# A change to a kernel

A Trainium2 kernel in Tile for eight cores. Each change is traced through the code before it is run; then its result is given, and at the end why.

## The inputs

From the reference program:

~~~python
D_MODEL = 2048
BATCH = 1
SEQ = 256
DEPTH = 1
CHUNK = 64
D_MIX = D_MODEL
D_ATTN = D_MIX // 2
D_POOL = D_MIX - D_ATTN
HEAD_DIM = 128
N_HEADS = D_ATTN // HEAD_DIM
POOL_WINDOWS = (2, 4, 8, 16)
N_POOL_GROUPS = len(POOL_WINDOWS)
POOL_GROUP_DIM = D_POOL // N_POOL_GROUPS
D_FF = ((8 * D_MODEL // 3 + 127) // 128) * 128
Q_BLOCK = 128
N_MOD = 9
D_IN_PROJ = 3 * D_ATTN + N_HEADS + D_POOL
EPS = 1e-6
kernel_name = "hybrid_fox_pool_macaron_block"
_drawn_inputs = setup_float32
def setup_float32(seed: int = 0) -> dict:
    key = jax.random.key(0)
    ks = jax.random.split(key, 20)
    L = DEPTH
    return {
        "x": _nrm(ks[0], (BATCH, SEQ, D_MODEL), 1.0),
        "c": _nrm(ks[1], (BATCH, D_MODEL), 1.0),
        "w_ada": _nrm(ks[2], (L, D_MODEL, N_MOD * D_MODEL), 0.5 * D_MODEL ** -0.5),
        "b_ada": _nrm(ks[3], (L, N_MOD * D_MODEL), 0.02),
        "ffn1_norm_g": 1.0 + _nrm(ks[4], (L, D_MODEL), 0.05),
        "ffn1_w_in": _nrm(ks[5], (L, D_MODEL, 2 * D_FF), D_MODEL ** -0.5),
        "ffn1_w_out": _nrm(ks[6], (L, D_FF, D_MODEL), D_FF ** -0.5),
        "mix_norm_g": 1.0 + _nrm(ks[7], (L, D_MODEL), 0.05),
        "w_in": _nrm(ks[8], (L, D_MODEL, D_IN_PROJ), D_MODEL ** -0.5),
        "b_forget": jax.random.uniform(ks[9], (L, N_HEADS), jnp.float32, 1.0, 4.0),
        "q_norm_g": 1.0 + _nrm(ks[10], (L, HEAD_DIM), 0.05),
        "k_norm_g": 1.0 + _nrm(ks[11], (L, HEAD_DIM), 0.05),
        "pool_w": _nrm(ks[12], (L, N_POOL_GROUPS, POOL_GROUP_DIM, POOL_GROUP_DIM), POOL_GROUP_DIM ** -0.5),
        "pool_scale": 1.0 + _nrm(ks[13], (L, D_POOL), 0.1),
        "w_out": _nrm(ks[14], (L, D_MIX, D_MODEL), D_MIX ** -0.5),
        "ffn2_norm_g": 1.0 + _nrm(ks[15], (L, D_MODEL), 0.05),
        "ffn2_w_in": _nrm(ks[16], (L, D_MODEL, 2 * D_FF), D_MODEL ** -0.5),
        "ffn2_w_out": _nrm(ks[17], (L, D_FF, D_MODEL), D_FF ** -0.5),
        "final_norm_g": 1.0 + _nrm(ks[18], (D_MODEL,), 0.05),
    }
def setup_float32(seed=0):
    import zlib
    import numpy as np
    out = dict(_drawn_inputs(seed))
    spreads = {}
    factors = {'b_ada': 2.884,
     'ffn1_norm_g': 7.48,
     'mix_norm_g': 5.109,
     'q_norm_g': 8.0,
     'k_norm_g': 8.0,
     'pool_scale': 2.864,
     'ffn2_norm_g': 7.303}
    for name, (base, spread) in spreads.items():
        noise = np.random.default_rng([zlib.crc32(name.encode()), seed]).standard_normal(out[name].shape)
        drawn = base * np.exp(spread * noise) if base else spread * noise
        out[name] = __import__('jax').numpy.asarray(drawn.astype(out[name].dtype))
    for name, factor in factors.items():
        out[name] = (out[name] * factor).astype(out[name].dtype)
    return out
def setup_inputs():
    return {k: jnp.asarray(v).astype(jnp.bfloat16) for k, v in setup_float32(0).items()}
~~~

## The kernel

This version passes the check below.

~~~python
import concourse.bass as bass
from concourse import mybir
BF = mybir.dt.bfloat16
F32 = mybir.dt.float32
I32 = mybir.dt.int32
AF = mybir.ActivationFunctionType
ALU = mybir.AluOpType
AX = mybir.AxisListType
GROUPS = [list(range(8))]
FF = 688
EPS = 1e-6
NEG = -1.0e30
KT = [(0, 115), (115, 115), (230, 115), (345, 115), (460, 114), (574, 114)]
CB = [(0, 256), (256, 256), (512, 176)]
AG_GROUPS = [[0, 1], [2], [3, 4], [5], [6, 7], [8]]
def input_shard_spec():
    a = ("core_a", "core_b", "hbm")
    return {
        "c": (None, a),
        "w_ada": (None, a, None),
        "ffn1_w_out": (None, a, None),
        "ffn2_w_out": (None, a, None),
        "b_forget": (None, a),
    }
def kernel(tc, ins, outs):
    nc = tc.nc
    out = outs[0]
    V, A, T, P = nc.vector, nc.scalar, nc.tensor, nc.gpsimd
    pid = nc.sync.partition_id()
    grp = pid // 2
    vpid = nc.vector.partition_id()
    vgrp = vpid // 2
    def mm(o, l, r, start, stop):
        return T.matmul(o, l, r, start=start, stop=stop)
    with tc.sbuf_pool(name="const", bufs=1) as cp, tc.sbuf_pool(
        name="wts", bufs=1
    ) as wp, tc.sbuf_pool(name="act", bufs=1) as ap_, tc.psum_pool(
        name="ps", bufs=1
    ) as pp:
        def bank(i, shape=(128, 512), dt=F32, name="bk"):
            return pp.tile(list(shape), dt, name=f"{name}{i}", tag=f"b{i}", bufs=1)
        gall = cp.tile([36, 9, 512], BF, name="gall")
        gath = [gall[:, g[0] : g[-1] + 1, :] for g in AG_GROUPS]
        wfall = cp.tile([128, 8, 2, 8], BF, name="wfall")
        rs = [cp.tile([128, 2048], BF, name=f"rs{h}") for h in range(2)]
        hz = [cp.tile([128, 128, 16], BF, name=f"hz{h}") for h in range(2)]
        ofull = [hz[h][:].rearrange("p t k -> p (t k)").rearrange("p (r f) -> p r f", r=8) for h in range(2)]
        shared = [gall[:], wfall[:]] + [t[:] for t in rs + hz]
        coll = tc.collective(replica_groups=GROUPS, shared_outs=shared, sems=29)
        cc = coll.__enter__()
        nsem = [0]
        def send(dst, src, acquire=None, **pat):
            sem = cc.sems[nsem[0]]
            nsem[0] += 1
            inc = cc.remote_dma_broadcast_einops(dst, src, remote_sem=sem, **pat)
            cc.wait_inc(sem, inc, acquire=[acquire if acquire is not None else dst])
        man = tc.manual_schedule()
        man.__enter__()
        wdmas = []
        small = []
        def sync_after(d, inst, why):
            tc.add_manual_dep(
                d.ins,
                inst.ins.name,
                mybir.DependencyInfo(mybir.DependencyClass.Sync, mybir.DependencyReason.DATA),
                reason=why,
            )
        def wdma(o, i, rate=330.0, hold=None):
            d = nc.sync.dma_start(out=o, in_=i)
            n = 2
            for v in o.shape:
                n *= v
            ahead, j = 0.0, len(wdmas) - 1
            while j >= 0 and ahead < 2.4:
                ahead += wdmas[j][1]
                j -= 1
            if j >= 0:
                sync_after(d, wdmas[j][0], "queue depth")
            if hold is not None:
                sync_after(d, hold, "an exchange goes first")
            wdmas.append((d, n / rate / 1e3))
            if small and (len(wdmas) <= 8 or len(wdmas) > 30):
                nc.sync.dma_start(**small.pop(0))
            return d
        xin, zns = [], []
        def load_x(h):
            t = wp.tile([128, 2048], BF, name=f"x{h}", tag="wo", bufs=6)
            zns.append(wp.tile([128, 2048], BF, name=f"zn{h}", tag="wo", bufs=6))
            for q in range(1 + h):
                n = 2048 // (1 + h)
                nc.sync.dma_start(
                    out=t[:, q * n : q * n + n],
                    in_=ins["x"][0, h * 128 : h * 128 + 128, q * n : q * n + n],
                )
            xin.append(t)
        ada_src = ins["w_ada"][0].rearrange("(k p) n -> p k n", p=128)
        ada_w = {}
        def load_ada(c, hold=None):
            t = wp.tile([128, 2, 2048], BF, name="ada", bufs=3)
            for q in range(4):
                wdma(
                    t[:, :, q * 512 : q * 512 + 512],
                    ada_src[:, :, c * 2048 + q * 512 : c * 2048 + q * 512 + 512],
                    hold=None if q else hold,
                )
            ada_w[c] = t
        def load_win(name, hold=None, at=1):
            src = ins[name][0].rearrange("(k p) (two n) -> p k two n", p=128, two=2)
            ts = []
            for k in range(16):
                t = wp.tile([128, 2, FF], BF, name="win", bufs=16)
                for a in range(2):
                    wdma(t[:, a, :], src[:, k, a, bass.ds(pid * FF, FF)], hold=hold if k == at and a == 0 else None)
                ts.append(t)
            return ts
        def load_wo(name, hold=None):
            src = ins[name][0]
            ts = []
            for i, (o, n) in enumerate(KT):
                t = wp.tile([128, 2048], BF, name="wo", bufs=6)
                for q in range(2):
                    wdma(
                        t[0:n, q * 1024 : q * 1024 + 1024],
                        src[o : o + n, q * 1024 : q * 1024 + 1024],
                        hold=None if i or q else hold,
                    )
                ts.append(t)
            return ts
        cv = cp.tile([2, 128], BF, name="cv")
        A.dma_start(out=cv[:], in_=ins["c"][0, :].rearrange("(k p) -> k p", p=128))
        load_x(0)
        wf = cp.tile([128, 2, 8], BF, name="wf")
        small.append(
            dict(
                out=wf[:],
                in_=ins["w_in"][0, bass.ds(pid * 256, 256), 3072:3080].rearrange("(k p) n -> p k n", p=128),
            )
        )
        vecs = cp.tile([51, 128], BF, name="vecs")
        for i, n in enumerate(["ffn1_norm_g", "mix_norm_g", "ffn2_norm_g"]):
            small.append(dict(out=vecs[i * 16 : i * 16 + 16, :], in_=ins[n][0, :].rearrange("(k p) -> k p", p=128)))
        bsrc = ins["b_ada"][0, :].rearrange("(c a f) -> a c f", c=9, a=4)
        small.append(dict(out=gall[32:36, :, :], in_=bsrc[:, :, :]))
        small.append(dict(out=vecs[48:49, :], in_=ins["q_norm_g"][0:1, :]))
        small.append(dict(out=vecs[49:50, :], in_=ins["k_norm_g"][0:1, :]))
        small.append(dict(out=vecs[50:51, :], in_=ins["pool_scale"][0:1, bass.ds(pid * 128, 128)]))
        load_ada(0)
        load_ada(1)
        load_x(1)
        xo = ap_.tile([128, 2048], BF, name="y", bufs=2)
        small.append(
            dict(
                out=xo[0:32, :],
                in_=ins["x"][0].rearrange("(h r) d -> h r d", h=2)[:, bass.ds(pid * 16, 16), :],
            )
        )
        bfg = cp.tile([128, 1], BF, name="bfg")
        small.append(dict(out=bfg[:], in_=ins["b_forget"][0:1, 0:1].to_broadcast([128, 1])))
        gfin = cp.tile([128, 256], BF, name="gfin")
        vi = cp.tile([128, 128], F32, name="vi")
        P.iota(vi[:], [[1, 128]], base=0, channel_multiplier=-1, allow_small_or_imprecise_dtypes=True)
        ri = cp.tile([36, 1], I32, name="ri")
        P.iota(ri[:], [[0, 1]], base=0, channel_multiplier=1)
        fi = cp.tile([128, 128], F32, name="fi")
        P.iota(fi[:], [[1, 128]], base=1, channel_multiplier=0, allow_small_or_imprecise_dtypes=True)
        vm = cp.tile([128, 128], I32, name="vm")
        P.iota(vm[:], [[1, 128]], base=128, channel_multiplier=-1)
        bi = cp.tile([128, 128], F32, name="bi")
        P.iota(bi[:], [[1, 8], [0, 16]], base=0, channel_multiplier=0, allow_small_or_imprecise_dtypes=True)
        ident = cp.tile([128, 128], BF, name="ident")
        V.tensor_scalar(ident[:], vi[:], 0.0, None, op0=ALU.is_equal)
        rif = cp.tile([36, 1], F32, name="rif")
        V.tensor_scalar(ri[:], ri[:], 3, None, op0=ALU.bitwise_and)
        V.tensor_copy(rif[:], ri[:])
        sel4 = cp.tile([36, 4], BF, name="sel4")
        V.tensor_scalar(sel4[:], fi[0:36, 0:4], -1.0, rif[:, 0:1], op0=ALU.add, op1=ALU.is_equal)
        epsb = cp.tile([128, 1], F32, name="epsb")
        V.memset(epsb[:], EPS)
        mhalf = cp.tile([128, 16], F32, name="mhalf")
        V.memset(mhalf[:], -0.5)
        def rsqrt_n(dst, src, n):
            m = ap_.tile([128, 2], F32, name="msm", bufs=2)
            w = src.shape[1]
            V.tensor_scalar(m[:, 0:w], src, n * EPS, None, op0=ALU.add)
            P.tensor_tensor(dst, m[:, 0:w], mhalf[:, 0:w], op=ALU.pow)
        zT = [None, None]
        ssx = cp.tile([128, 2, 4], F32, name="ssx")
        def prep_x(h):
            ss = ssx[:, h, :]
            zn, x = zns[h], xin[h]
            if h:
                A.activation(zn[:], x[:], AF.Square, accum_out=ss[:, 2:3])
                rsqrt_n(ss[:, 3:4], ss[:, 2:3], 2048)
                return
            A.activation(zn[:, 0:1024], x[:, 0:1024], AF.Square, accum_out=ss[:, 0:1])
            V.scalar_tensor_tensor(
                zn[:, 1024:2048], x[:, 1024:2048], 1.0, x[:, 1024:2048],
                op0=ALU.mult, op1=ALU.mult, accum_out=ss[:, 1:2],
            )
            V.tensor_add(ss[:, 2:3], ss[:, 0:1], ss[:, 1:2])
            rsqrt_n(ss[:, 3:4], ss[:, 2:3], 2048)
            scale_x(0)
        def scale_x(h):
            for g in range(2):
                c = slice(g * 1024, g * 1024 + 1024)
                V.tensor_scalar(zns[h][:, c], xin[h][:, c], ssx[:, h, 3:4], 2048.0**0.5, op0=ALU.mult, op1=ALU.mult)
        wz = cp.tile([128, 512], BF, name="wz")
        V.memset(wz[:], 0.5)
        def warm(n, b):
            pw = bank(b, name="warm")
            for _ in range(n):
                mm(pw[:], ident[:], wz[:], True, True)
        def prep_T(h, banks):
            ts = [bank(b, (128, 8, 128), BF, "zT") for b in banks]
            for k in range(16):
                T.transpose(ts[k % 2][:, k // 2, :], zns[h][:, k * 128 : k * 128 + 128], ident[:])
            zT[h] = ts
        pc = bank(5, (128, 2), BF, "pc")
        T.transpose(pc[:], cv[:], ident[0:2, 0:2])
        cact = cp.tile([128, 2], F32, name="cact")
        A.activation(cact[:], pc[:], AF.Silu)
        cb = cp.tile([128, 2, 32], BF, name="cb")
        A.activation(cb[:], cact[:].unsqueeze(2).to_broadcast([128, 2, 32]), AF.Copy)
        warm(8, 2)
        prep_x(0)
        prep_T(0, (6, 7))
        parts = {}
        chunk_of = {c: (i, j) for i, g in enumerate(AG_GROUPS) for j, c in enumerate(g)}
        def ada_mm(c, b, later=False):
            i, j = chunk_of[c]
            if j == 0:
                parts[i] = cp.tile([128, 2, 512], BF, name="part", bufs=2)
            pa = bank(b, name="pa")
            for k in range(2):
                for a in range(4):
                    last = T.matmul(
                        pa[32 * a : 32 * a + 32, :],
                        cb[:, k, :],
                        ada_w[c][:, k, a * 512 : a * 512 + 512],
                        start=k == 0,
                        stop=k == 1,
                        tile_position=(0, 32 * a),
                    )
            def finish(eng=A):
                if eng is A:
                    d = A.activation(parts[i][:, j, :], pa[:], AF.Copy)
                else:
                    d = V.tensor_copy(parts[i][:, j, :], pa[:])
                if j == len(AG_GROUPS[i]) - 1:
                    send(
                        gath[i][0:32, :, :].rearrange("p c f -> p (c f)"),
                        parts[i][0:128:32, 0 : j + 1, :].rearrange("p c f -> p (c f)"),
                        acquire=gath[i][0:32, :, :],
                        repeat="R a f -> S (R a) f",
                    )
                return d
            if later:
                return finish
            d = finish(V if c == 0 else A)
            return d if c > 1 else last
        ada_mm(0, 0)
        warm(3, 2)
        last = ada_mm(1, 1)
        send(
            wfall[:].rearrange("p r k n -> p r (k n)"),
            wf[:].rearrange("p k n -> p (k n)"),
            acquire=wfall[:],
            repeat="R p f -> S p R f",
        )
        win1 = load_win("ffn1_w_in", hold=last)
        pv = bank(5, (128, 51), BF, "pv")
        T.transpose(pv[:], vecs[:], ident[0:51, 0:51])
        gcol = cp.tile([128, 51], F32, name="gcol")
        V.tensor_copy(gcol[:], pv[:])
        prep_x(1)
        modc = cp.tile([128, 9, 16], F32, name="modc")
        def mods(i, b):
            g = AG_GROUPS[i]
            pm = bank(b, (128, 3, 16), F32, "pm")
            for j, c in enumerate(g):
                for q in range(4):
                    mm(pm[:, j, q:16:4], gath[i][:, j, q * 128 : q * 128 + 128], sel4[:], True, True)
            for j, c in enumerate(g):
                if c % 3 == 0:
                    V.tensor_copy(modc[:, c, :], pm[:, j, :])
                elif c % 3 == 1:
                    s = c // 3
                    V.scalar_tensor_tensor(
                        modc[:, c, :], pm[:, j, :], 1.0, gcol[:, s * 16 : s * 16 + 16],
                        op0=ALU.add, op1=ALU.mult,
                    )
                else:
                    V.tensor_scalar(modc[:, c, :], pm[:, j, :], 1.0 if c == 5 else 0.5, None, op0=ALU.mult)
        warm(8, 0)
        mods(0, 2)
        h1 = [hz[h][:].rearrange("p t k -> p (t k)").rearrange("p (k t) -> p k t", k=16) for h in range(2)]
        def modulate(h):
            for k in range(16):
                src = zT[h][k % 2][:, k // 2, :]
                if k % 2 == 0:
                    V.tensor_scalar(
                        h1[h][:, k, :], src, modc[:, 1, k : k + 1], modc[:, 0, k : k + 1],
                        op0=ALU.mult, op1=ALU.add,
                    )
                else:
                    A.activation(
                        h1[h][:, k, :], src, AF.Identity,
                        scale=modc[:, 1, k : k + 1], bias=modc[:, 0, k : k + 1],
                    )
        modulate(0)
        scale_x(1)
        wo1 = load_wo("ffn1_w_out")
        load_ada(2)
        x32 = cp.tile([128, 2, 16, 16], F32, name="x32")
        def own_x(b):
            px = bank(b, (128, 16, 32), BF, "px")
            for k in range(16):
                T.transpose(px[:, k, :], xo[0:32, k * 128 : k * 128 + 128], ident[0:32, 0:32])
            V.tensor_copy(x32[:], px[:].rearrange("p k (h t) -> p h t k", h=2))
        def ffn_in(pw, lhs, w, k):
            for (o, n), p in zip(CB, pw):
                mm(p[:, 0 : 2 * n], lhs(k), w[k][:, :, o : o + n], k == 0, k == 15)
        def ffn_tail(pw, lhs, w, k0=13):
            for (o, n), p in zip(CB, pw):
                for k in range(k0, 16):
                    mm(p[:, 0 : 2 * n], lhs(k), w[k][:, :, o : o + n], False, k == 15)
        def ffn_act(pw):
            a = ap_.tile([128, FF], BF, name="actv", bufs=2)
            for (o, n), p in zip(CB, pw):
                s = ap_.tile([128, 256], F32, name="silu", bufs=2)
                A.activation(s[:, 0:n], p[:, 0:n], AF.Silu)
                V.tensor_mul(a[:, o : o + n], s[:, 0:n], p[:, n : 2 * n])
            return a
        def ffn_T1(a, b):
            pt = bank(b, (128, 3, 128), BF, "pt")
            aT = ap_.tile([128, 6, 128], BF, name="actT", bufs=2)
            for i in range(3):
                o, n = KT[i]
                T.transpose(pt[0:n, i, :], a[:, o : o + n], ident[:])
            A.activation(aT[0:115, 0:3, :], pt[0:115], AF.Copy)
            return aT
        def ffn_T2(a, aT, b):
            pt = bank(b, (128, 3, 128), BF, "pt")
            for i in range(3, 6):
                o, n = KT[i]
                T.transpose(pt[0:n, i - 3, :], a[:, o : o + n], ident[:])
            V.tensor_copy(aT[0:114, 4:6, :], pt[0:114, 1:3, :])
            V.tensor_copy(aT[0:115, 3, :], pt[0:115, 0, :])
        def evac(y, j, p):
            c = slice(j * 512, j * 512 + 512)
            if j % 2:
                return V.tensor_copy(y[:, c], p)
            return A.activation(y[:, c], p, AF.Copy)
        def y_tile():
            return ap_.tile([128, 2048], BF, name="y", bufs=2)
        def rs_send(h, y, i):
            c = slice(i * 1024, i * 1024 + 1024)
            send(rs[h][:, c], y[:, c], rearrange="R (S t) f -> S (R t) f", sizes={"t": 16})
        sel16 = cp.tile([128, 16], BF, name="sel16")
        ones = cp.tile([128, 128], F32, name="ones")
        identf = cp.tile([128, 128], F32, name="identf")
        def view(bk):
            return bk[:, 0:256].rearrange("p (t k) -> p t k", k=16)
        def chain1(h, s, bk, E=V):
            t = ap_.tile([128, 16, 16], F32, name="t3", bufs=1)
            q = ap_.tile([128, 16, 16], F32, name="sq", bufs=2)
            r = ap_.tile([128, 16], F32, name="red", bufs=2)
            ps = view(bk)
            for k in range(16):
                mm(ps[:, :, k], rs[h][:, k * 128 : k * 128 + 128], sel16[:], True, True)
            V.tensor_mul(t[:], ps, modc[:, 3 * s + 2, :].unsqueeze(1).to_broadcast([128, 16, 16]))
            E.tensor_add(x32[:, h], x32[:, h], t[:])
            E.tensor_mul(q[:], x32[:, h], x32[:, h])
            def reduce():
                V.tensor_reduce(r[:], q[:], axis=AX.X, op=ALU.add)
                return r
            return reduce() if E is V else reduce
        bc = lambda c: modc[:, c, :].unsqueeze(1).to_broadcast([128, 16, 16])
        def chain2(h, s, bk, r, scaled=True, E=V):
            mm(bk[:, 256:272], ones[:], r[:], True, True)
            m = ap_.tile([128, 16], F32, name="msq", bufs=2)
            V.tensor_scalar(m[:], bk[:, 256:272], 1.0 / 2048, EPS, op0=ALU.mult, op1=ALU.add)
            rr = ap_.tile([128, 16], F32, name="rr", bufs=2)
            P.tensor_tensor(rr[:], m[:], mhalf[:], op=ALU.pow)
            xs = ap_.tile([128, 16, 16], F32, name="xs", bufs=2)
            if scaled:
                E.tensor_mul(xs[:], x32[:, h], bc(3 * s + 4))
            return rr, xs, scaled
        def chain3(h, s, rr, xs, scaled, E=V, later=False):
            hl = ap_.tile([128, 16, 16], BF, name="hl", bufs=2)
            if not scaled:
                E.tensor_mul(xs[:], x32[:, h], bc(3 * s + 1))
            E.tensor_mul(xs[:], xs[:], rr[:].unsqueeze(2).to_broadcast([128, 16, 16]))
            E.tensor_add(hl[:], xs[:], bc(3 * s))
            def go():
                send(
                    hz[h][:].rearrange("p t k -> p (t k)").rearrange("p (r f) -> p r f", r=8),
                    hl[:].rearrange("p t k -> p (t k)"),
                    acquire=hz[h][:],
                    repeat="R p f -> S p R f",
                )
            if later:
                return go
            go()
        lh1 = [lambda k, h=h: h1[h][:, k, :] for h in range(2)]
        lhh = [lambda k, h=h: hz[h][:, :, k] for h in range(2)]
        wA = [bank(i, name="w") for i in (0, 1, 2)]
        wB = None
        kb = 0
        for k in range(16):
            ffn_in(wA, lh1[0], win1, k)
            if k == 3:
                prep_T(1, (3, 4))
                modulate(1)
            if k in (7, 9, 11, 13):
                if wB is None:
                    wB = [bank(i, name="w") for i in (3, 4, 5)]
                ffn_in(wB, lh1[1], win1, kb)
                kb += 1
        wu = wp.tile([128, 16, 257], BF, name="wu")
        V.tensor_copy(
            wu[:, :, 256:257], wfall[:].rearrange("p r k n -> p (r k) n")[:, :, bass.ds(vpid, 1)]
        )
        aA = ffn_act(wA)
        V.tensor_scalar(vm[:], vm[:], 15, None, op0=ALU.bitwise_and)
        V.tensor_scalar(sel16[:], vm[:, 0:16], 0.0, None, op0=ALU.is_equal)
        V.memset(ones[:], 1.0)
        V.tensor_scalar(identf[:], vi[:], 0.0, None, op0=ALU.is_equal)
        s2 = cp.tile([128, 128], F32, name="s2")
        V.tensor_scalar(s2[:], vm[:], 0.0, None, op0=ALU.is_equal)
        def fill1(n):
            nonlocal kb
            for _ in range(n):
                if kb < 16:
                    ffn_in(wB, lh1[1], win1, kb)
                    kb += 1
        fill1(3)
        aTA = ffn_T1(aA, 7)
        fill1(1)
        ffn_T2(aA, aTA, 6)
        fill1(1)
        own_x(7)
        oA = [bank(i, name="o") for i in (0, 1, 2, 6)]
        def out_k(o, aT, w, k, js=range(4)):
            n = KT[k][1]
            for j in js:
                last = mm(o[j][:], aT[0:n, k, :], w[k][0:n, j * 512 : j * 512 + 512], k == 0, k == 5)
            return last
        for k in range(4):
            out_k(oA, aTA, wo1, k)
        load_ada(3)
        load_ada(4)
        yA = y_tile()
        for j in range(4):
            out_k(oA, aTA, wo1, 4, [j])
            out_k(oA, aTA, wo1, 5, [j])
            evac(yA, j, oA[j][:])
            if j % 2:
                rs_send(0, yA, j // 2)
        fill1(1)
        ada_mm(2, 7)
        fill1(16)
        aB = ffn_act(wB)
        ada_mm(3, 7)
        mods(1, 0)
        cA = bank(6, name="chain")
        rA = chain1(0, 0, cA)
        ada_mm(4, 1)
        aTB = ffn_T1(aB, 0)
        ffn_T2(aB, aTB, 2)
        warm(4, 3)
        rrA = chain2(0, 0, cA, rA, scaled=False)
        wqkv = wp.tile([128, 16, 3, 128], BF, name="wqkv")
        msrc = ins["w_in"][0].rearrange("(k p) n -> p k n", p=128)
        qsrc = ins["w_in"][0][:, 0:3072].rearrange("(k p) (three n) -> p k three n", p=128, three=3)
        for k in range(0, 16, 4):
            for i in range(3):
                wdma(wqkv[:, k : k + 4, i, :], qsrc[:, k : k + 4, i, bass.ds(pid * 128, 128)], 180.0)
            wdma(wu[:, k : k + 4, 0:256], msrc[:, k : k + 4, bass.ds(grp * 256 + 3080, 256)])
        load_ada(5)
        wpool = wp.tile([128, 2, 128], BF, name="wpool")
        wdma(
            wpool[:],
            ins["pool_w"][0].rearrange("g (i c) d -> c (g i) d", i=2)[
                :, bass.ds(grp * 2, 2), bass.ds((pid % 2) * 128, 128)
            ],
        )
        wmo = wp.tile([128, 2, 2048], BF, name="wmo", bufs=1)
        for i in range(2):
            for q in range(2):
                wdma(
                    wmo[:, i, q * 1024 : q * 1024 + 1024],
                    ins["w_out"][0, bass.ds(pid * 128 + i * 1024, 128), q * 1024 : q * 1024 + 1024],
                )
        def out_j(y, h, aT, w, j, b):
            o = bank(b, name="o")
            for k in range(6):
                n = KT[k][1]
                mm(o[:], aT[0:n, k, :], w[k][0:n, j * 512 : j * 512 + 512], k == 0, k == 5)
            evac(y, j, o[:])
        scr = cp.tile([128, 1], F32, name="scr")
        def exp_table():
            A.activation(scr[:], epsb[:], AF.Exp)
        yB = y_tile()
        out_j(yB, 1, aTB, wo1, 0, 3)
        mods(2, 5)
        chain3(0, 1, *rrA)
        out_j(yB, 1, aTB, wo1, 1, 4)
        rs_send(1, yB, 0)
        out_j(yB, 1, aTB, wo1, 2, 3)
        out_j(yB, 1, aTB, wo1, 3, 4)
        rs_send(1, yB, 1)
        exp_table()
        warm(3, 0)
        tri = cp.tile([128, 2, 128], BF, name="tri")
        V.tensor_scalar(tri[:, 0, :], vi[:], 0.0, None, op0=ALU.is_ge)
        V.memset(tri[:, 1, :], 1.0)
        cmask = cp.tile([128, 128], BF, name="cmask")
        V.tensor_scalar(cmask[:], vi[:], 0.0, NEG, op0=ALU.is_gt, op1=ALU.mult)
        nb = cp.tile([128, 1], F32, name="nb")
        V.tensor_copy(nb[:], bfg[:])
        gk = cp.tile([128, 1], F32, name="gk")
        V.tensor_scalar(gk[:], gcol[:, 49:50], 128.0**0.5, None, op0=ALU.mult)
        wt = cp.tile([128, 4], F32, name="wt")
        for g in range(4):
            V.memset(wt[:, g : g + 1], float(2 << g))
        wc = cp.tile([128, 3], F32, name="wc")
        V.tensor_copy(wc[:, 0:1], wt[:, bass.ds(vgrp, 1)])
        V.reciprocal(wc[:, 1:2], wc[:, 0:1])
        V.tensor_scalar(wc[:, 2:3], wc[:, 0:1], -128.0, None, op0=ALU.add)
        band = cp.tile([128, 3, 128], BF, name="band")
        bt = cp.tile([128, 2, 128], F32, name="bt")
        V.tensor_scalar(bt[:, 0, :], vi[:], wc[:, 0:1], None, op0=ALU.is_lt)
        V.scalar_tensor_tensor(bt[:, 0, :], vi[:], 0.0, bt[:, 0, :], op0=ALU.is_ge, op1=ALU.mult)
        V.scalar_tensor_tensor(band[:, 1, :], bt[:, 0, :], wc[:, 1:2], ident[:], op0=ALU.mult, op1=ALU.subtract)
        V.tensor_scalar(bt[:, 1, :], fi[:], wc[:, 0:1], None, op0=ALU.min)
        V.reciprocal(bt[:, 1, :], bt[:, 1, :])
        V.tensor_mul(bt[:, 0, :], bt[:, 0, :], bt[:, 1, :])
        V.tensor_sub(band[:, 0, :], bt[:, 0, :], ident[:])
        V.tensor_scalar(band[:, 2, :], vi[:], wc[:, 2:3], wc[:, 1:2], op0=ALU.is_lt, op1=ALU.mult)
        kT = cp.tile([128, 2, 128], BF, name="kT")
        vv = cp.tile([128, 2, 128], BF, name="vv")
        uu = cp.tile([128, 2, 256], BF, name="uu")
        nlf = cp.tile([128, 2, 2, 128], BF, name="nlf")
        def qkvu_banks(b0, b1):
            return bank(b0, name="pq"), bank(b1, (128, 257), F32, "pu")
        def qkvu(h, pq, pu, k0, k1):
            for k in range(k0, k1):
                mm(pq[:, 0:384], lhh[h](k), wqkv[:, k, :, :].rearrange("p a f -> p (a f)"), k == 0, k == 15)
                mm(pu[:], lhh[h](k), wu[:, k, :], k == 0, k == 15)
        def attn1(h, pq, pu):
            ss = ap_.tile([128, 4], F32, name="ssq", bufs=2)
            junk = ap_.tile([128, 2, 128], F32, name="junk", bufs=2)
            z = ap_.tile([128, 8], F32, name="zf", bufs=2)
            for i in range(2):
                A.activation(junk[:, i, :], pq[:, i * 128 : i * 128 + 128], AF.Square, accum_out=ss[:, i : i + 1])
            V.tensor_scalar(z[:, 0:1], pu[:, 256:257], nb[:, 0:1], -1.0, op0=ALU.add, op1=ALU.mult)
            V.scalar_tensor_tensor(z[:, 1:2], z[:, 0:1], -1.0, z[:, 0:1], op0=ALU.mult, op1=ALU.max)
            rsqrt_n(ss[:, 2:4], ss[:, 0:2], 128)
            A.activation(z[:, 2:3], z[:, 1:2], AF.Exp, scale=-1.0)
            A.activation(z[:, 2:3], z[:, 2:3], AF.Ln, bias=1.0)
            A.activation(z[:, 4:5], z[:, 0:1], AF.Exp, scale=0.0)
            qk = ap_.tile([128, 2, 128], BF, name="qk", bufs=2)
            V.tensor_scalar(qk[:, 0, :], pq[:, 0:128], ss[:, 2:3], None, op0=ALU.mult)
            V.tensor_scalar(qk[:, 1, :], pq[:, 128:256], ss[:, 3:4], None, op0=ALU.mult)
            yield
            V.scalar_tensor_tensor(z[:, 3:4], z[:, 0:1], 0.0, z[:, 2:3], op0=ALU.max, op1=ALU.add)
            V.tensor_copy(nlf[:, h, 0, :], z[:, 3:4].to_broadcast([128, 128]))
            yield qk, z
        def attn2(h, qk, z, pq, pu, b, bk):
            pt = [bank(i, (128, 128), BF, "pqt") for i in (b, bk)]
            for i in range(2):
                T.transpose(pt[i][:], qk[:, i, :], ident[:])
            qT = ap_.tile([128, 128], BF, name="qT", bufs=2)
            V.tensor_scalar(qT[:], pt[0][:], gcol[:, 48:49], None, op0=ALU.mult)
            V.tensor_scalar(kT[:, h, :], pt[1][:], gk[:, 0:1], None, op0=ALU.mult)
            A.activation(uu[:, h, :], pu[:, 0:256], AF.Copy)
            V.tensor_sub(nlf[:, h, 1, :], z[:, 3:4].to_broadcast([128, 128]), nlf[:, h, 0, :])
            V.tensor_copy(vv[:, h, :], pq[:, 256:384])
            return qT
        def attn3(h, qT, b):
            n = h + 1
            N = 128 * n
            S = bank(b, (128, 256), F32, "S")
            tr2 = tri[:].rearrange("p a b -> p (a b)")
            mm(S[:, 0:N], qT[:], kT[:, 0:n, :].rearrange("p a b -> p (a b)"), True, False)
            mm(S[:, N - 128 : N], ident[:], cmask[:], False, False)
            for lo in range(2):
                if h:
                    mm(S[:, 128:256], nlf[:, 1, lo, :], tri[:, 0, :], False, False)
                mm(S[:, 0:N], nlf[:, 0, lo, :], tr2[:, 0:N], False, lo == 1)
            st = ap_.tile([128, 4], F32, name="st", bufs=2)
            V.tensor_reduce(st[:, 0:1], S[:, 0:N], axis=AX.X, op=ALU.max, negate=True)
            pr = ap_.tile([128, 256], F32, name="pr", bufs=1)
            A.activation(pr[:, 0:N], S[:, 0:N], AF.Exp, bias=st[:, 0:1], accum_out=st[:, 1:2])
            V.reciprocal(st[:, 2:3], st[:, 1:2])
            pn = ap_.tile([128, 2, 128], BF, name="pn", bufs=2)
            V.tensor_scalar(pn[:, 0:n, :].rearrange("p a b -> p (a b)"), pr[:, 0:N], st[:, 2:3], None, op0=ALU.mult)
            return pn
        def pool1(h, mixT, b1, b2, between=lambda: None):
            pp1 = bank(b1, (128, 2, 128), F32, "pp1")
            for i in range(2):
                mm(pp1[:, i, :], uu[:, h, i * 128 : i * 128 + 128], band[:, h, :], True, h == 0)
                if h:
                    mm(pp1[:, i, :], uu[:, 0, i * 128 : i * 128 + 128], band[:, 2, :], False, True)
            pT = ap_.tile([128, 2, 128], BF, name="pT", bufs=2)
            A.activation(pT[:], pp1[:], AF.Copy)
            between()
            pp2 = bank(b2, (128, 128), F32, "pp2")
            for i in range(2):
                mm(pp2[:], wpool[:, i, :], pT[:, i, :], i == 0, i == 1)
            A.activation(mixT[:, 1, :], pp2[:], AF.Copy, scale=gcol[:, 50:51])
        def attn4(h, pn, b1):
            n = h + 1
            ppt = bank(b1, (128, 2, 128), BF, "ppt")
            for i in range(n):
                T.transpose(ppt[:, i, :], pn[:, i, :], ident[:])
            pnT = ap_.tile([128, 2, 128], BF, name="pnT", bufs=2)
            V.tensor_copy(pnT[:, 0:n, :], ppt[:, 0:n, :])
            return pnT
        def attn5(h, pnT, mixT, b2):
            n = h + 1
            po = bank(b2, (128, 128), F32, "po")
            for i in range(n):
                mm(po[:], vv[:, i, :], pnT[:, i, :], i == 0, i == n - 1)
            V.tensor_copy(mixT[:, 0, :], po[:])
        def mix_out(h, mixT, banks):
            y = y_tile()
            for j in range(4):
                o = bank(banks[j % len(banks)], name="o")
                for k in (1, 0):
                    mm(o[:], mixT[:, k, :], wmo[:, k, j * 512 : j * 512 + 512], k == 1, k == 0)
                last = evac(y, j, o[:])
                if j % 2:
                    rs_send(h, y, j // 2)
            return last
        def mix_tile():
            return ap_.tile([128, 2, 128], BF, name="mixT", bufs=2)
        xf = cp.tile([128, 2, 256], F32, name="xf")
        def rows_copy(h):
            xc = ap_.tile([128, 2, 8, 16], F32, name="xc", bufs=1)
            P.tensor_copy(xc[:], x32[:, h].rearrange("p t (b j) -> p j b t", j=2))
            return xc
        def rows_mm(h, xc, b):
            pr = bank(b, (128, 256), F32, "rows")
            for j in range(2):
                mm(pr[:, j * 128 : j * 128 + 128], xc[:, j].rearrange("p b t -> p (b t)"), identf[:], True, True)
            V.tensor_copy(xf[:, h, :], pr[:])
        pqA, puA = qkvu_banks(0, 1)
        qkvu(0, pqA, puA, 0, 16)
        load_ada(6)
        load_ada(7)
        a1 = attn1(0, pqA, puA)
        next(a1)
        cB = bank(6, name="chain")
        reduceB = chain1(1, 0, cB, P)
        qkA, zA = next(a1)
        pqB, puB = qkvu_banks(3, 2)
        warm(4, 4)
        qTA = attn2(0, qkA, zA, pqA, puA, 4, 7)
        rB = reduceB()
        pnA = attn3(0, qTA, 0)
        ada_mm(5, 5)
        rrB = chain2(1, 0, cB, rB, E=P)
        send_hB = chain3(1, 1, *rrB, E=P, later=True)
        mA = mix_tile()
        pool1(0, mA, 4, 7, lambda: warm(3, 5))
        ptA = attn4(0, pnA, 4)
        warm(1, 5)
        attn5(0, ptA, mA, 1)
        mix_out(0, mA, (0, 4, 5, 7))
        send_hB()
        mods(3, 1)
        ada_mm(6, 6)
        warm(2, 0)
        last = ada_mm(7, 5)
        win2 = load_win("ffn2_w_in", last, 0)
        warm(4, 0)
        cA = bank(6, name="chain")
        rA = chain1(0, 1, cA)
        warm(4, 0)
        qkvu(1, pqB, puB, 0, 2)
        mods(4, 7)
        rrA = chain2(0, 1, cA, rA)
        chain3(0, 2, *rrA)
        qkvu(1, pqB, puB, 2, 16)
        b1 = attn1(1, pqB, puB)
        next(b1)
        qkB, zB = next(b1)
        xcA = rows_copy(0)
        warm(4, 1)
        qTB = attn2(1, qkB, zB, pqB, puB, 5, 4)
        pnB = attn3(1, qTB, 5)
        mB = mix_tile()
        wA = [bank(i, name="w") for i in (0, 1, 2)]
        ffA = lambda *ks: [ffn_in(wA, lhh[0], win2, k) for k in ks]
        pool1(1, mB, 7, 3, lambda: ffA(0, 1))
        ptB = attn4(1, pnB, 7)
        ffA(2)
        attn5(1, ptB, mB, 4)
        last = mix_out(1, mB, (5, 7, 3, 4))
        wo2 = load_wo("ffn2_w_out", last)
        ffA(3, 4)
        rows_mm(0, xcA, 5)
        ffA(5, 6, 7)
        A.activation(scr[:], epsb[:], AF.Silu)
        ffA(8)
        cB = bank(6, name="chain")
        rB = chain1(1, 1, cB)
        load_ada(8)
        for b in range(8):
            nc.sync.dma_start(
                out=gfin[b * 16 : b * 16 + 16, :],
                in_=ins["final_norm_g"][b * 256 : b * 256 + 256].unsqueeze(0).to_broadcast([16, 256]),
            )
        ffA(9, 10, 11)
        rrB = chain2(1, 1, cB, rB)
        chain3(1, 2, *rrB)
        ffA(12)
        xcB = rows_copy(1)
        ffn_tail(wA, lhh[0], win2)
        aA = ffn_act(wA)
        warm(2, 5)
        aTA = ffn_T1(aA, 7)
        ffn_T2(aA, aTA, 6)
        kb = 0
        wB = [bank(i, name="w") for i in (3, 4, 5)]
        def fill2(n):
            nonlocal kb
            for _ in range(n):
                if kb < 13:
                    ffn_in(wB, lhh[1], win2, kb)
                    kb += 1
                elif kb == 13:
                    ffn_tail(wB, lhh[1], win2)
                    kb = 16
        def out_j(y, aT, w, j, b):
            o = bank(b, name="o")
            for k in range(6):
                n = KT[k][1]
                mm(o[:], aT[0:n, k, :], w[k][0:n, j * 512 : j * 512 + 512], k == 0, k == 5)
            c = slice(j * 512, j * 512 + 512)
            if j % 2:
                A.activation(y[:, c], o[:], AF.Copy)
            else:
                V.tensor_copy(y[:, c], o[:])
        def fin_send(h, y, i):
            send(
                rs[h][64 * i : 64 * i + 64, :].rearrange("p (r f) -> p r f", r=8),
                y[:, i * 1024 : i * 1024 + 1024],
                acquire=rs[h][64 * i : 64 * i + 64, :],
                rearrange="R (S t) (b f) -> S (b t) R f", sizes={"t": 16, "b": 4},
            )
        selg = cp.tile([36, 2, 128], BF, name="selg")
        rg = cp.tile([36, 2], F32, name="rg")
        for hf in range(2):
            V.tensor_scalar(rg[:, hf : hf + 1], rif[:], 2.0, float(hf), op0=ALU.mult, op1=ALU.add)
            V.tensor_scalar(selg[:, hf, :], bi[0:36, :], rg[:, hf : hf + 1], None, op0=ALU.is_equal)
        gate = cp.tile([128, 256], F32, name="gate")
        def gate_rows(b):
            pg = bank(b, (128, 256), F32, "pg")
            for hf in range(2):
                mm(pg[:], selg[:, hf, :], gath[5][:, 0, hf * 256 : hf * 256 + 256], hf == 0, hf == 1)
            A.activation(gate[:], pg[:], AF.Copy, scale=0.5)
        yA = y_tile()
        for j in range(4):
            out_j(yA, aTA, wo2, j, (0, 1, 2, 7)[j])
            if j % 2:
                fin_send(0, yA, j // 2)
        def fin2(h, bk):
            for r in range(8):
                mm(bk[:, 0:256], ident[:], rs[h][:, r * 256 : r * 256 + 256], r == 0, r == 7)
            t = ap_.tile([128, 256], F32, name="t3", bufs=1)
            junk = ap_.tile([128, 256], F32, name="junk", bufs=2)
            ss = ap_.tile([128, 4], F32, name="ssf", bufs=2)
            V.tensor_mul(t[:], bk[:, 0:256], gate[:])
            V.tensor_add(xf[:, h, :], xf[:, h, :], t[:])
            V.scalar_tensor_tensor(
                junk[:], xf[:, h, :], 1.0, xf[:, h, :], op0=ALU.mult, op1=ALU.mult, accum_out=ss[:, 0:1]
            )
            return ss
        def fin3(h, bk, ss):
            mm(bk[:, 256:257], s2[:], ss[:, 0:1], True, True)
            if h:
                A.activation(ss[:, 2:3], bk[:, 256:257], AF.Sqrt, scale=1.0 / 2048, bias=epsb[:, 0:1])
                V.reciprocal(ss[:, 1:2], ss[:, 2:3])
            else:
                V.tensor_scalar(ss[:, 2:3], bk[:, 256:257], 1.0 / 2048, EPS, op0=ALU.mult, op1=ALU.add)
                P.tensor_tensor(ss[:, 1:2], ss[:, 2:3], mhalf[:, 0:1], op=ALU.pow)
            o = ap_.tile([128, 256], BF, name="on", bufs=2)
            V.scalar_tensor_tensor(o[:], xf[:, h, :], ss[:, 1:2], gfin[:], op0=ALU.mult, op1=ALU.mult)
            for i in range(2):
                send(
                    ofull[h][:, 4 * i : 4 * i + 4, :],
                    o[64 * i : 64 * i + 64, :],
                    repeat="R (b t) f -> S (R t) b f", sizes={"t": 16},
                )
        def fin4(h):
            for q in range(2):
                c = slice(q * 1024, q * 1024 + 1024)
                (nc.scalar if h and q else nc.sync).dma_start(
                    out=out[0, h * 128 : h * 128 + 128, c],
                    in_=ofull[h][:, q * 4 : q * 4 + 4, :].rearrange("p b f -> p (b f)"),
                )
        fill2(3)
        ada_mm(8, 7)
        fill2(2)
        rows_mm(1, xcB, 0)
        fill2(2)
        gate_rows(1)
        bkA = bank(6, name="fin")
        ssA = fin2(0, bkA)
        fill2(4)
        fin3(0, bkA, ssA)
        fill2(16)
        fin4(0)
        aB = ffn_act(wB)
        warm(2, 1)
        aTB = ffn_T1(aB, 7)
        warm(2, 1)
        ffn_T2(aB, aTB, 6)
        A.activation(scr[:], epsb[:], AF.Sqrt)
        yB = y_tile()
        for j in range(4):
            out_j(yB, aTB, wo2, j, (3, 4)[j % 2])
            if j % 2:
                fin_send(1, yB, j // 2)
        warm(12, 1)
        bkB = bank(0, name="fin")
        ssB = fin2(1, bkB)
        fin3(1, bkB, ssB)
        fin4(1)
        man.__exit__(None, None, None)
        coll.__exit__(None, None, None)
~~~

## The check

Each version is built for the chip and then run in the instruction-level simulator with its race detector on. The run must end, and the outputs must be finite and agree with the reference within bounds. A version can fail by a data race, a semaphore race, a deadlock, NaN or inf, wrong values, a read of memory that it has not written, or a refusal by the build. The simulator fills memory that was never written with NaN and refuses most reads of bytes that still belong to an earlier tile. Tile gives a tile its slot at its first write; tiles of one tag take their slots in the order in which the code first writes them, while other ready work may be reordered; a deadlock over slots is found when the kernel is built.

## Change 1, to the kernel above

~~~diff
--- before.py
+++ after.py
@@ -356,6 +356,7 @@
         def rs_send(h, y, i):
             c = slice(i * 1024, i * 1024 + 1024)
             send(rs[h][:, c], y[:, c], rearrange="R (S t) f -> S (R t) f", sizes={"t": 16})
+        scr = cp.tile([128, 1], F32, name="scr")
         sel16 = cp.tile([128, 16], BF, name="sel16")
         ones = cp.tile([128, 128], F32, name="ones")
         identf = cp.tile([128, 128], F32, name="identf")
@@ -376,22 +377,29 @@
                 return r
             return reduce() if E is V else reduce
         bc = lambda c: modc[:, c, :].unsqueeze(1).to_broadcast([128, 16, 16])
-        def chain2(h, s, bk, r, scaled=True, E=V):
-            mm(bk[:, 256:272], ones[:], r[:], True, True)
+        def chain2(h, s, bk, r, table, E=V):
+            xs = ap_.tile([128, 16, 16], F32, name="xs", bufs=2)
+            rr = ap_.tile([128, 16], F32, name="rr", bufs=2)
             m = ap_.tile([128, 16], F32, name="msq", bufs=2)
-            V.tensor_scalar(m[:], bk[:, 256:272], 1.0 / 2048, EPS, op0=ALU.mult, op1=ALU.add)
-            rr = ap_.tile([128, 16], F32, name="rr", bufs=2)
-            P.tensor_tensor(rr[:], m[:], mhalf[:], op=ALU.pow)
-            xs = ap_.tile([128, 16, 16], F32, name="xs", bufs=2)
-            if scaled:
-                E.tensor_mul(xs[:], x32[:, h], bc(3 * s + 4))
-            return rr, xs, scaled
-        def chain3(h, s, rr, xs, scaled, E=V, later=False):
+            if table:
+                mm(bk[:, 256:272], ones[:], r[:], True, True)
+                if s is not None:
+                    E.tensor_mul(xs[:], x32[:, h], bc(3 * s + 4))
+                A.activation(m[:], bk[:, 256:272], AF.Sqrt, scale=1.0 / 2048, bias=epsb[:, 0:1])
+                V.reciprocal(rr[:], m[:])
+                return rr[:], xs
+            mm(bk[0:16, 256:257], r[:], ones[:, 0:1], True, True)
+            E.tensor_mul(xs[:], x32[:, h], bc(3 * s + 4))
+            V.tensor_scalar(m[0:16, 0:1], bk[0:16, 256:257], 1.0 / 2048, EPS, op0=ALU.mult, op1=ALU.add)
+            P.tensor_tensor(rr[0:16, 0:1], m[0:16, 0:1], mhalf[0:16, 0:1], op=ALU.pow)
+            def spread():
+                mm(bk[:, 272:288], rr[0:16, 0:1].to_broadcast([16, 128]), identf[0:16, 0:16], True, True)
+                return bk[:, 272:288], xs
+            return spread
+        def chain3(h, s, rr, xs, later=False):
             hl = ap_.tile([128, 16, 16], BF, name="hl", bufs=2)
-            if not scaled:
-                E.tensor_mul(xs[:], x32[:, h], bc(3 * s + 1))
-            E.tensor_mul(xs[:], xs[:], rr[:].unsqueeze(2).to_broadcast([128, 16, 16]))
-            E.tensor_add(hl[:], xs[:], bc(3 * s))
+            V.tensor_mul(xs[:], xs[:], rr.unsqueeze(2).to_broadcast([128, 16, 16]))
+            V.tensor_add(hl[:], xs[:], bc(3 * s))
             def go():
                 send(
                     hz[h][:].rearrange("p t k -> p (t k)").rearrange("p (r f) -> p r f", r=8),
@@ -461,6 +469,7 @@
         ada_mm(2, 7)
         fill1(16)
         aB = ffn_act(wB)
+        A.activation(scr[:], epsb[:], AF.Sqrt)
         ada_mm(3, 7)
         mods(1, 0)
         cA = bank(6, name="chain")
@@ -469,7 +478,7 @@
         aTB = ffn_T1(aB, 0)
         ffn_T2(aB, aTB, 2)
         warm(4, 3)
-        rrA = chain2(0, 0, cA, rA, scaled=False)
+        rrA = chain2(0, None, cA, rA, True)
         wqkv = wp.tile([128, 16, 3, 128], BF, name="wqkv")
         msrc = ins["w_in"][0].rearrange("(k p) n -> p k n", p=128)
         qsrc = ins["w_in"][0][:, 0:3072].rearrange("(k p) (three n) -> p k three n", p=128, three=3)
@@ -498,12 +507,12 @@
                 n = KT[k][1]
                 mm(o[:], aT[0:n, k, :], w[k][0:n, j * 512 : j * 512 + 512], k == 0, k == 5)
             evac(y, j, o[:])
-        scr = cp.tile([128, 1], F32, name="scr")
         def exp_table():
             A.activation(scr[:], epsb[:], AF.Exp)
         yB = y_tile()
         out_j(yB, 1, aTB, wo1, 0, 3)
         mods(2, 5)
+        V.tensor_mul(rrA[1][:], x32[:, 0], bc(4))
         chain3(0, 1, *rrA)
         out_j(yB, 1, aTB, wo1, 1, 4)
         rs_send(1, yB, 0)
@@ -559,14 +568,17 @@
             rsqrt_n(ss[:, 2:4], ss[:, 0:2], 128)
             A.activation(z[:, 2:3], z[:, 1:2], AF.Exp, scale=-1.0)
             A.activation(z[:, 2:3], z[:, 2:3], AF.Ln, bias=1.0)
+            A.activation(uu[:, h, :], pu[:, 0:256], AF.Copy)
             A.activation(z[:, 4:5], z[:, 0:1], AF.Exp, scale=0.0)
             qk = ap_.tile([128, 2, 128], BF, name="qk", bufs=2)
-            V.tensor_scalar(qk[:, 0, :], pq[:, 0:128], ss[:, 2:3], None, op0=ALU.mult)
-            V.tensor_scalar(qk[:, 1, :], pq[:, 128:256], ss[:, 3:4], None, op0=ALU.mult)
-            yield
+            V.tensor_mul(
+                qk[:], pq[:, 0:256].rearrange("p (a f) -> p a f", a=2),
+                ss[:, 2:4].unsqueeze(2).to_broadcast([128, 2, 128]),
+            )
             V.scalar_tensor_tensor(z[:, 3:4], z[:, 0:1], 0.0, z[:, 2:3], op0=ALU.max, op1=ALU.add)
             V.tensor_copy(nlf[:, h, 0, :], z[:, 3:4].to_broadcast([128, 128]))
-            yield qk, z
+            V.tensor_sub(nlf[:, h, 1, :], z[:, 3:4].to_broadcast([128, 128]), nlf[:, h, 0, :])
+            return qk, z
         def attn2(h, qk, z, pq, pu, b, bk):
             pt = [bank(i, (128, 128), BF, "pqt") for i in (b, bk)]
             for i in range(2):
@@ -574,11 +586,8 @@
             qT = ap_.tile([128, 128], BF, name="qT", bufs=2)
             V.tensor_scalar(qT[:], pt[0][:], gcol[:, 48:49], None, op0=ALU.mult)
             V.tensor_scalar(kT[:, h, :], pt[1][:], gk[:, 0:1], None, op0=ALU.mult)
-            A.activation(uu[:, h, :], pu[:, 0:256], AF.Copy)
-            V.tensor_sub(nlf[:, h, 1, :], z[:, 3:4].to_broadcast([128, 128]), nlf[:, h, 0, :])
-            V.tensor_copy(vv[:, h, :], pq[:, 256:384])
             return qT
-        def attn3(h, qT, b):
+        def attn3(h, qT, b, pq):
             n = h + 1
             N = 128 * n
             S = bank(b, (128, 256), F32, "S")
@@ -589,27 +598,31 @@
                 if h:
                     mm(S[:, 128:256], nlf[:, 1, lo, :], tri[:, 0, :], False, False)
                 mm(S[:, 0:N], nlf[:, 0, lo, :], tr2[:, 0:N], False, lo == 1)
+            yield
             st = ap_.tile([128, 4], F32, name="st", bufs=2)
             V.tensor_reduce(st[:, 0:1], S[:, 0:N], axis=AX.X, op=ALU.max, negate=True)
             pr = ap_.tile([128, 256], F32, name="pr", bufs=1)
             A.activation(pr[:, 0:N], S[:, 0:N], AF.Exp, bias=st[:, 0:1], accum_out=st[:, 1:2])
+            V.tensor_copy(vv[:, h, :], pq[:, 256:384])
             V.reciprocal(st[:, 2:3], st[:, 1:2])
             pn = ap_.tile([128, 2, 128], BF, name="pn", bufs=2)
             V.tensor_scalar(pn[:, 0:n, :].rearrange("p a b -> p (a b)"), pr[:, 0:N], st[:, 2:3], None, op0=ALU.mult)
-            return pn
-        def pool1(h, mixT, b1, b2, between=lambda: None):
+            yield pn
+        def pool1(h, mixT, b1, b2):
             pp1 = bank(b1, (128, 2, 128), F32, "pp1")
             for i in range(2):
                 mm(pp1[:, i, :], uu[:, h, i * 128 : i * 128 + 128], band[:, h, :], True, h == 0)
                 if h:
                     mm(pp1[:, i, :], uu[:, 0, i * 128 : i * 128 + 128], band[:, 2, :], False, True)
+            yield
             pT = ap_.tile([128, 2, 128], BF, name="pT", bufs=2)
             A.activation(pT[:], pp1[:], AF.Copy)
-            between()
+            yield
             pp2 = bank(b2, (128, 128), F32, "pp2")
             for i in range(2):
                 mm(pp2[:], wpool[:, i, :], pT[:, i, :], i == 0, i == 1)
             A.activation(mixT[:, 1, :], pp2[:], AF.Copy, scale=gcol[:, 50:51])
+            yield
         def attn4(h, pn, b1):
             n = h + 1
             ppt = bank(b1, (128, 2, 128), BF, "ppt")
@@ -624,7 +637,7 @@
             for i in range(n):
                 mm(po[:], vv[:, i, :], pnT[:, i, :], i == 0, i == n - 1)
             V.tensor_copy(mixT[:, 0, :], po[:])
-        def mix_out(h, mixT, banks):
+        def mix_out(h, mixT, banks, between=lambda: None):
             y = y_tile()
             for j in range(4):
                 o = bank(banks[j % len(banks)], name="o")
@@ -633,6 +646,8 @@
                 last = evac(y, j, o[:])
                 if j % 2:
                     rs_send(h, y, j // 2)
+                if j == 1:
+                    between()
             return last
         def mix_tile():
             return ap_.tile([128, 2, 128], BF, name="mixT", bufs=2)
@@ -650,26 +665,32 @@
         qkvu(0, pqA, puA, 0, 16)
         load_ada(6)
         load_ada(7)
-        a1 = attn1(0, pqA, puA)
-        next(a1)
-        cB = bank(6, name="chain")
-        reduceB = chain1(1, 0, cB, P)
-        qkA, zA = next(a1)
+        qkA, zA = attn1(0, pqA, puA)
         pqB, puB = qkvu_banks(3, 2)
         warm(4, 4)
         qTA = attn2(0, qkA, zA, pqA, puA, 4, 7)
+        cB = bank(6, name="chain")
+        reduceB = chain1(1, 0, cB, P)
+        mA = mix_tile()
+        sA, uA = attn3(0, qTA, 0, pqA), pool1(0, mA, 4, 7)
+        next(sA)
+        next(uA)
+        evac5 = ada_mm(5, 5, later=True)
+        pnA = next(sA)
+        next(uA)
         rB = reduceB()
-        pnA = attn3(0, qTA, 0)
-        ada_mm(5, 5)
-        rrB = chain2(1, 0, cB, rB, E=P)
-        send_hB = chain3(1, 1, *rrB, E=P, later=True)
-        mA = mix_tile()
-        pool1(0, mA, 4, 7, lambda: warm(3, 5))
+        warm(1, 5)
+        next(uA)
         ptA = attn4(0, pnA, 4)
-        warm(1, 5)
+        spreadB = chain2(1, 0, cB, rB, False, E=P)
+        evac5()
         attn5(0, ptA, mA, 1)
-        mix_out(0, mA, (0, 4, 5, 7))
-        send_hB()
+        def finB():
+            sends.append(chain3(1, 1, *spreadB(), later=True))
+        sends = []
+        mix_out(0, mA, (0, 4, 5, 7), finB)
+        A.activation(scr[:], epsb[:], AF.Sqrt)
+        sends[0]()
         mods(3, 1)
         ada_mm(6, 6)
         warm(2, 0)
@@ -679,22 +700,27 @@
         cA = bank(6, name="chain")
         rA = chain1(0, 1, cA)
         warm(4, 0)
-        qkvu(1, pqB, puB, 0, 2)
+        qkvu(1, pqB, puB, 0, 1)
         mods(4, 7)
-        rrA = chain2(0, 1, cA, rA)
+        qkvu(1, pqB, puB, 1, 4)
+        rrA = chain2(0, 1, cA, rA, True)
+        exp_table()
         chain3(0, 2, *rrA)
-        qkvu(1, pqB, puB, 2, 16)
-        b1 = attn1(1, pqB, puB)
-        next(b1)
-        qkB, zB = next(b1)
+        qkvu(1, pqB, puB, 4, 16)
+        qkB, zB = attn1(1, pqB, puB)
         xcA = rows_copy(0)
         warm(4, 1)
         qTB = attn2(1, qkB, zB, pqB, puB, 5, 4)
-        pnB = attn3(1, qTB, 5)
         mB = mix_tile()
+        sB, uB = attn3(1, qTB, 5, pqB), pool1(1, mB, 7, 3)
+        next(sB)
+        next(uB)
+        pnB = next(sB)
+        next(uB)
         wA = [bank(i, name="w") for i in (0, 1, 2)]
         ffA = lambda *ks: [ffn_in(wA, lhh[0], win2, k) for k in ks]
-        pool1(1, mB, 7, 3, lambda: ffA(0, 1))
+        ffA(0, 1)
+        next(uB)
         ptB = attn4(1, pnB, 7)
         ffA(2)
         attn5(1, ptB, mB, 4)
@@ -714,9 +740,9 @@
                 in_=ins["final_norm_g"][b * 256 : b * 256 + 256].unsqueeze(0).to_broadcast([16, 256]),
             )
         ffA(9, 10, 11)
-        rrB = chain2(1, 1, cB, rB)
-        chain3(1, 2, *rrB)
+        spreadB = chain2(1, 1, cB, rB, False)
         ffA(12)
+        chain3(1, 2, *spreadB())
         xcB = rows_copy(1)
         ffn_tail(wA, lhh[0], win2)
         aA = ffn_act(wA)
~~~

### Trace

1. Hunks in order, with no judgement yet.
 - `scr` moves up, before `sel16`; its tag and shape stay.
 - `chain2` gains a `table` argument. The true path uses ScalarE Sqrt and a VectorE reciprocal. The false path reduces to `bk[0:16, 256:257]`, then `spread()` writes `bk[:, 272:288]`. `chain3` loses `E` and `scaled`.
 - A Sqrt on `scr` follows `aB = ffn_act(wB)`. The first `chain2` call gets `s=None`, and `V.tensor_mul(rrA[1][:], x32[:, 0], bc(4))` comes after `mods(2, 5)`.
 - `attn1` becomes a plain function. It takes in the `uu` copy and the second `nlf` write, and makes `qk` in one `tensor_mul`.
 - `attn2` loses the `uu`, `nlf` and `vv` lines. `attn3` takes `pq`, becomes a generator and gets the `vv` copy.
 - `pool1` becomes a generator; `mix_out` gets `between`.
 - The call sequences for h=0 and h=1 are reordered. `ada_mm(5, 5, later=True)` returns a deferred evacuation that runs after `warm(1, 5)`.
 - The last `chain2`/`chain3` pair is split around `ffA(12)`.

2. `scr`: `exp_table` writes it after its new definition, and so does the Sqrt after `ffn_act(wB)`. It is only written, always by ScalarE. Its source `epsb` is set by `V.memset(epsb[:], EPS)` near the start. Nothing wrong here.

3. `chain2`, true path. `ones` times `r` gives a [128,16] sum in `bk[:, 256:272]`. Sqrt with scale 1/2048 and bias `epsb`, then a reciprocal, equals the former power of -0.5. For `s=None`, is `xs` read unwritten? `chain3(0, 1, *rrA)` reads it, and the new `V.tensor_mul(rrA[1][:], x32[:, 0], bc(4))` writes all of it just before. Channel 4 of `modc` belongs to `AG_GROUPS[2] = [3, 4]`, filled by `mods(2, 5)`. The old unscaled path used `bc(3*1+1)`, the same channel. The write closes the question.

4. `chain2`, false path. Stationary `r` is [128,16] and moving `ones[:, 0:1]` is [128,1], so the output is [16,1] on partitions 0 to 15, one sum per token. `spread` uses K=16 with a [16,128] broadcast as stationary and `identf[0:16, 0:16]` as moving. Output column t is rr[t] on all 128 partitions. Both matmuls start a group in bank 6; clearing written-bits does not clear data, and no group is open there. `chain3` reads `bk[:, 272:288]` as its only PSUM input, with `xs` in SBUF, which is within the Trainium skill's PSUM page limit of one PSUM tensor for VectorE. GpSimd touches only `rr`, `m`, `mhalf`, `x32`, `modc` and `xs`, all SBUF. `identf` is written before `own_x`. The arithmetic agrees with the old form.

5. `attn1`. `qk[:]` is [128,2,128], `pq[:, 0:256]` viewed as two rows of 128, and `ss[:, 2:4]` broadcast along the last axis: q scaled by column 2, k by column 3, as before. `z[:, 3:4]` is written before both `nlf` writes. `uu[:, h, :]` is written before `pool1` reads it. Fine for values.

6. The `vv` move, for h=0. Which banks are live? `pqA, puA = qkvu_banks(0, 1)` puts `pqA` under tag `b0`, with `bufs=1`. The call is `attn3(0, qTA, 0, pqA)`, and inside it stands `S = bank(b, (128, 256), F32, "S")` with b=0: tag `b0` again.
 First trip, `next(sA)`: the first S matmul is S's first write, so S needs the only slot of `b0`. That slot belongs to `pqA` until all of its accessors have run. Its readers are the two Squares, the `qk` multiply, and now `V.tensor_copy(vv[:, h, :], pq[:, 256:384])`. The old code had that copy in `attn2`, ahead of S.
 Second trip, `pnA = next(sA)`: VectorE issues `tensor_reduce(st[:, 0:1], S[:, 0:N], ...)`; ScalarE issues the Exp on S; only then comes the `vv` copy.

7. Can the `vv` copy overtake the reduce? The code runs under `man = tc.manual_schedule()`, and the reduce and the copy are both on VectorE, whose queue the Trainium skill's PSUM page gives as strict FIFO. The reduce needs S's matmuls, these need the release of `pqA`, that release needs the copy, and the copy stands behind the reduce. The loop closes: S matmul → copy → reduce → S matmul. If a scheduler were free to move the copy forward, it would first have to accept a use of `pqA` written after S's first write. No printed line gives S another slot.

8. The same question for h=1: `pqB, puB = qkvu_banks(3, 2)`, and S is `bank(5)`. The copy from bank 3 comes before `pp2`, which takes bank 3 in the last stage of `pool1(1, mB, 7, 3)`. Here the order is sound, so the collision is peculiar to h=0.

9. The deferred `ada_mm`. `evac5 = ada_mm(5, 5, later=True)` writes `pa` under tag `b5`. `warm(1, 5)` then makes `pw = bank(5)` and writes it, and `evac5()` comes later still. The `warm` matmul needs the slot that `pa` keeps until `A.activation(parts[i][:, j, :], pa[:], AF.Copy)`.
 That activation follows, on ScalarE, the `mixT[:, 1, :]` copy from `pp2`. The `pp2` matmuls are issued on TensorE after `warm`, at the third `next(uA)`, and TensorE's MATMULs run in program order. So `warm` → `pa` evacuation → `pp2` copy → `pp2` matmul → `warm`: a second, independent cycle. Step 6's loop is met earlier in the program.

10. Remaining places. `pool1(0, mA, 4, 7)` takes bank 4 after `pt` in 4 and 7 was read in `attn2`. `attn5(0, ptA, mA, 1)` takes bank 1, whose `puA` was last read in `attn1`. `finB` fills `sends` at j=1, before `sends[0]()`. The final `spreadB` in bank 6 is consumed by `chain3(1, 2, ...)` before `ffn_T2(aA, aTA, 6)` reuses that bank. The `wA` tile in bank 2 comes after `puB`'s last read. These hold.

11. Weighing. Two waits on PSUM slots cannot be met, and neither depends on timing. The earlier is tag `b0`: S needs a slot whose holder is still to be read behind S's own reader. Tag `b5` repeats the pattern. The alternative, a refused read of bytes that changed owner, would require the slot to be handed over before `pqA`'s last read, whereas a release depends on all accessors. A deadlock over slots, found when the kernel is built, is the forecast.

Verdict before the run: it deadlocks (chance of passing: 3 in 100).

### Result

The version deadlocked.

~~~text
concourse.bass_interp.DeadlockException: Deadlock detected!
Tile S0_925 (needed by I-926, InstMatmult from kernel.py::34) is waiting for a slot of tag 'b0' of pool 'ps' (bufs=1); all of that tag's slots are held by pq0_824.
If the tiles on a line above must be live at the same time, raise bufs= for their tag or give some of them another tag.
Core 0, ins I-927, InstMatmult from kernel.py::34 deadlocked waiting for instruction I-926, InstMatmult from kernel.py::34 to start in instruction I-927
Core 0, ins I-928, InstMatmult from kernel.py::34 deadlocked waiting for instruction I-927, InstMatmult from kernel.py::34 to start in instruction I-928
Core 0, ins I-935, InstMatmult from kernel.py::236 deadlocked waiting for instruction I-932, InstMatmult from kernel.py::34 to start in instruction I-935
Core 0, ins I-936, InstMatmult from kernel.py::236 deadlocked waiting for instruction I-935, InstMatmult from kernel.py::236 to start in instruction I-936
Core 0, ins I-937, InstMatmult from kernel.py::236 deadlocked waiting for instruction I-936, InstMatmult from kernel.py::236 to start in instruction I-937
Core 0, ins I-938, InstMatmult from kernel.py::236 deadlocked waiting for instruction I-936, InstMatmult from kernels/kernel
~~~

## Trying a fix

Steps 6 and 7 found this fault: S0_925 wants the one slot of 'b0', held by pq0_824 until the late `vv` copy. Step 9 found the unreported twin on `b5`. Each new tile needs another bank: 7 for S, 1 for `warm`.

~~~diff
--- before.py
+++ after.py
@@ -673,5 +673,5 @@
         reduceB = chain1(1, 0, cB, P)
         mA = mix_tile()
-        sA, uA = attn3(0, qTA, 0, pqA), pool1(0, mA, 4, 7)
+        sA, uA = attn3(0, qTA, 7, pqA), pool1(0, mA, 4, 7)
         next(sA)
         next(uA)
@@ -680,5 +680,5 @@
         next(uA)
         rB = reduceB()
-        warm(1, 5)
+        warm(1, 1)
         next(uA)
         ptA = attn4(0, pnA, 4)
~~~

Bank 7's transpose is read by the `kT` write that S needs anyway, and `pp2` takes bank 7 after the reduce and the Exp were issued. Bank 0 is next wanted by `mix_out`, after the `vv` copy. Bank 1's `puA` is finished in `attn1`, and `warm` has no reader to delay `po`. Both cycles open with the late copies kept. The remaining risk is an unseen fault in the split `chain2` or its broadcast stationary operand. Chance of passing: 86 in 100.

The patched version passed the check.

The run confirms that the two bank changes together remove the build's deadlock; it tested neither hunk alone and did not run on a chip. The patch cures the fault and keeps the late `vv` copy and the deferred `evac5()`. `pp2` now also waits in bank 7 for S's readers, but its `pT` copy already follows the Exp on ScalarE. The copy could instead return ahead of S, and `evac5()` ahead of `warm`.

## Why change 1 failed

The deciding rule is that a slot stays with a tile until its last accessor has run, and a tile of the same tag with `bufs=1` waits for that. The message does not state the rule but agrees with it. Before the change the `vv` copy stood in `attn2`, ahead of S's first write, and `ada_mm(5, 5)` evacuated `pa` before any later tile of `b5` was written.

On a chip. The build stops while the instructions are being ordered, so no program exists and nothing reaches a chip.

The trace in hindsight. The forecast was right. Steps 6 and 7 decided it, and the message settles step 7's doubt whether the copy could be moved forward: the build found S waiting. The second cycle, of step 9, follows from the code, but the build stopped at the first, so it was not run alone. The patched version does not have it, since `warm(1, 1)` uses bank 1, whose `puA` was last read in `attn1`.

To carry over. When a change moves a tile's last read later under `tc.manual_schedule()`, check every later tile that needs its slot: if the moved read now stands behind anything that waits for that later tile's first write, on one engine as on `b0` or through another engine's queue as on `b5`, the slot wait closes a cycle.
